# A change to a kernel

A Trainium2 kernel in raw Bass. Each change is traced through the code before it is run; then its result is given, and at the end why.

## The inputs

From the reference program:

~~~python
D_MODEL = 1024
BATCH = 1
SEQ = 512
DEPTH = 2
DEC_BATCH = 8
DEC_SEQ = 1
PAST_LEN = 4096
PAGE_SIZE = 128
A_HEADS = 8
A_NOPE = 64
A_ROPE = 32
A_V = 64
A_Q_LORA = 384
A_KV_LORA = 256
ROPE_BASE = 10000.0
ATT_BLOCK = 128
SM_SCALE = (A_NOPE + A_ROPE) ** -0.5
B_HEADS = 4
B_DK = 128
B_DV = 128
B_CHUNK = 16
C_WIDTH = D_MODEL
C_KERNEL = 3
D_FF = ((8 * D_MODEL // 3 + 127) // 128) * 128
RMS_EPS = 1e-6
N_AB_LAYERS = (DEPTH + 1) // 2
N_C_LAYERS = DEPTH // 2
AB_SPLITS = (A_Q_LORA, A_KV_LORA, A_ROPE, B_HEADS * B_DK, B_HEADS * B_DK, B_HEADS * B_DV, B_HEADS * B_DV)
AB_IN = A_Q_LORA + A_KV_LORA + A_ROPE + 2 * B_HEADS * B_DK + 2 * B_HEADS * B_DV
AB_MIX = A_HEADS * A_V + B_HEADS * B_DV
kernel_name = 'hybrid_mla_hgrn2_shortconv_macaron_step'
_drawn_inputs = setup_inputs
def setup_inputs(seed: int = 0) -> dict:
    key = jax.random.key(seed)
    ks = jax.random.split(key, 24)
    f32 = jnp.float32
    n_pages = PAST_LEN // PAGE_SIZE
    n_pool = (DEC_BATCH * n_pages * 5) // 4
    def w(k, shape, fan_in):
        return jax.random.normal(k, shape, f32) * (fan_in ** -0.5)
    def gain(k, shape):
        return 1.0 + 0.05 * jax.random.normal(k, shape, f32)
    page_table = jax.random.permutation(ks[6], n_pool)[:DEC_BATCH * n_pages].reshape(DEC_BATCH, n_pages).astype(jnp.int32)
    return {
        'x_prompt': jax.random.normal(ks[0], (BATCH, SEQ, D_MODEL), f32),
        'x_sample': jax.random.normal(ks[1], (DEC_BATCH, DEC_SEQ, D_MODEL), f32),
        'cache_ckv': jax.random.normal(ks[2], (N_AB_LAYERS, n_pool, PAGE_SIZE, A_KV_LORA), f32),
        'cache_kpe': jax.random.normal(ks[3], (N_AB_LAYERS, n_pool, PAGE_SIZE, A_ROPE), f32),
        'state_hgrn': 0.5 * jax.random.normal(ks[4], (N_AB_LAYERS, DEC_BATCH, B_HEADS, B_DK, B_DV), f32),
        'state_conv': jax.random.normal(ks[5], (N_C_LAYERS, DEC_BATCH, C_KERNEL - 1, C_WIDTH), f32),
        'page_table': page_table,
        'norm_g': gain(ks[7], (DEPTH, 3, D_MODEL)),
        'final_norm_g': gain(ks[8], (D_MODEL,)),
        'w_ffn_gate': w(ks[9], (DEPTH, 2, D_MODEL, D_FF), D_MODEL),
        'w_ffn_up': w(ks[10], (DEPTH, 2, D_MODEL, D_FF), D_MODEL),
        'w_ffn_down': w(ks[11], (DEPTH, 2, D_FF, D_MODEL), D_FF),
        'w_in_ab': w(ks[12], (N_AB_LAYERS, D_MODEL, AB_IN), D_MODEL),
        'g_q_lora': gain(ks[13], (N_AB_LAYERS, A_Q_LORA)),
        'g_kv_lora': gain(ks[14], (N_AB_LAYERS, A_KV_LORA)),
        'w_uq': w(ks[15], (N_AB_LAYERS, A_Q_LORA, A_HEADS * (A_NOPE + A_ROPE)), A_Q_LORA),
        'w_ukv': w(ks[16], (N_AB_LAYERS, A_KV_LORA, A_HEADS * (A_NOPE + A_V)), A_KV_LORA),
        'hgrn_lower_bound': 0.1 * jax.random.normal(ks[17], (DEPTH + 1, B_HEADS * B_DK), f32),
        'g_hgrn_out': gain(ks[18], (N_AB_LAYERS, B_DV)),
        'w_out_ab': w(ks[19], (N_AB_LAYERS, AB_MIX, D_MODEL), AB_MIX),
        'w_in_c': w(ks[20], (N_C_LAYERS, D_MODEL, 3 * C_WIDTH), D_MODEL),
        'w_conv_c': w(ks[21], (N_C_LAYERS, C_KERNEL, C_WIDTH), C_KERNEL),
        'w_out_c': w(ks[22], (N_C_LAYERS, C_WIDTH, D_MODEL), C_WIDTH),
    }
def setup_inputs(seed=0):
    import zlib
    import numpy as np
    out = dict(_drawn_inputs(seed))
    spreads = {}
    factors = {'cache_ckv': 2.826, 'cache_kpe': 5.191, 'g_q_lora': 8.0}
    for name, (base, spread) in spreads.items():
        noise = np.random.default_rng([zlib.crc32(name.encode()), seed]).standard_normal(out[name].shape)
        drawn = base * np.exp(spread * noise) if base else spread * noise
        out[name] = jnp.asarray(drawn.astype(out[name].dtype))
    for name, factor in factors.items():
        out[name] = (out[name] * factor).astype(out[name].dtype)
    return out
~~~

## The kernel

This version passes the check below. Parts that the changes do not touch are left out, as marked.

~~~python
from contextlib import ExitStack
import numpy as np
import concourse.bass as bass
from concourse import mybir
from concourse.alu_op_type import AluOpType as ALU
F32 = mybir.dt.float32
F32R = mybir.dt.float32r
I32 = mybir.dt.int32
ACT = mybir.ActivationFunctionType
AX = mybir.AxisListType
P = 128
D_MODEL, SEQ, BATCH_D, D_FF = 1024, 512, 8, 2816
NT = SEQ + BATCH_D
# ... lines 14 to 16 left out
HEADS, NOPE, ROPE, VDIM, Q_LORA, KV_LORA = 8, 64, 32, 64, 384, 256
QC, CC = Q_LORA // P, KV_LORA // P
BH, DK = 4, 128
CHUNK = 16
PAGE, PAGES, POOL = 128, 32, 320
SM_SCALE = (NOPE + ROPE) ** -0.5
EPS = 1e-6
NEG = -1e30
# ... lines 25 to 40 left out
    U0[_name], G0[_name] = _u, _g
    _u, _g = _u + _units, _g + _groups
# ... lines 43 to 64 stand in the diff
    with ctx:
        sems = {}
        def S(name):
            if name not in sems:
                sems[name] = ctx.enter_context(nc.semaphore(name))
            return sems[name]
# ... lines 71 to 77 left out
        TOK = NT * 4
# ... lines 79 to 82 left out
        at_t = top[0]
        t1, t2, t3, acc = [tile(n, [P, NT]) for n in ("t1", "t2", "t3", "acc")]
        r = tile("r", [P, NT])
        cst = tile("cst", [P, C_W])
# ... lines 87 to 89 left out
        at_kpe = top[0]
        k_pe = tile("k_pe", [P, NT])
        rope_r = tile("rope_r", [P, NT])
        lb = tile("lb", [P, 4, BH])
        at_h = top[0]
        h_hi = tile("h_hi", [P, KC, NT], F32R)
        h_lo = tile("h_lo", [P, KC, NT], F32R)
        at_a = top[0]
        a_hi = tile("a_hi", [P, FC, NT], F32R)
        a_lo = tile("a_lo", [P, FC, NT], F32R)
        at_e = top[0]
        def tiles_at(start, *specs):
            out = []
            for name, shape, *dt in specs:
                out.append(tile(name, shape, dt[0] if dt else F32, offset=start))
                start += (int(np.prod(shape[1:])) * 4 + 31) // 32 * 32
            assert start <= nc.sbuf_usable_end, (name, start, nc.sbuf_usable_end)
# ... lines 107 to 114 stand in the diff
                                               ("v_t", [P, BLOCKS, HEADS * VDIM]), ("prob", [P, 10, P]), ("prob_t", [P, 10, P]))
        cq_hi, cq_lo, ckv_hi, ckv_lo, squares = tiles_at(
            at_h, ("cq_hi", [P, QC, NT], F32R), ("cq_lo", [P, QC, NT], F32R), ("ckv_hi", [P, CC, NT], F32R),
            ("ckv_lo", [P, CC, NT], F32R), ("squares", [P, 4, NT]))
        st0, st1, v_diag0 = tiles_at(at_h + 10 * TOK, *[(n, [P, BH, P]) for n in ("st0", "st1", "v_diag0")])
# ... lines 120 to 163 stand in the diff
        def split_hi(n0, step=None):
            n = n0 if step is None else n0 + step
            slot = n0 % 3
            nc.scalar.wait_ge(S(f"w_loaded{slot}"), 16 * (n0 // 3 + 1) + (0 if step is None else step.loads))
# ... lines 168 to 182 left out
        def multiply(slot, g, hi, lo, k0, chunks, first, last, wait_chunk=None):
# ... lines 184 to 218 left out
        def chunk_act(res, d, dd, split=True):
# ... lines 220 to 231 left out
        def chunk_dve(res, d, dd, split=True):
# ... lines 233 to 259 left out
        def over(eng, peel, total, per, body, tail=0):
# ... lines 261 to 274 left out
        def tri(b):
            return b * (b + 1) // 2
# ... lines 277 to 311 stand in the diff
                skip_runtime_bounds_check_because="DVE has clamped the entries to the pool")
            return [values[JOB * e:JOB * (e + 1)] for e in range(jobs)]
        @block.sync
        def _(sp):
# ... lines 316 to 329 left out
            sp.dma_start(pages[:], dram["pages"]).then_inc(S("pages_loaded"), 16)
            n_cache = -(-(U0["ab_out"] + 3) // 3) * 3
            stream(3, n_cache)
            sp.wait_ge(S("pages_ready"), 1)
# ... lines 334 to 340 stand in the diff
                    if k % 4 == 0:
# ... lines 342 to 349 stand in the diff
                sp.wait_ge(S("y_ready"), n + 1)
                sp.dma_start(dram["y"][:, n], x[:, n, :]).then_inc(S("y_stored"), 16)
            sp.wait_ge(S("y_stored"), 16 * KC)
        @block.gpsimd
        def _(pool):
# ... lines 355 to 379 left out
            for b in range(BATCH_D):
                pool.wait_ge(S("s_new"), b + 1)
# ... lines 382 to 399 stand in the diff
            pool.dma_start(dram["conv_s"][:, :, 1, :], c_last[:]).then_inc(S("conv_s_stored"), 16)
# ... lines 401 to 405 left out
        def _(act):
# ... lines 407 to 483 left out
            def hgrn():
                def keep(m):
                    act.wait_ge(S("att_mm"), m + 1)
                    if m >= 3:
                        act.wait_ge(S("o_mm"), m - 2)
                    act.activation(kdv[m % 3][:].rearrange("p a d -> p (a d)"), bank[m % 2][:, 0:2 * P], ACT.Copy).then_inc(S("kv_kept"), 1)
# ... lines 490 to 512 left out
                for h in range(BH):
                    for hf in range(2):
                        act.wait_ge(S("o_summed"), 2 * h + hf + 1)
                        act.activation(o_fac[:, h, half[hf]], bank[4 + (2 * h + hf) % 4][:, 0:HALF], ACT.Ln,
                                       bias=cst[:, C_EPS:C_EPS + 1], scale=1.0 / DK).then_inc(S("o_log"), 1)
# ... lines 518 to 530 left out
            def qkv():
                n0 = U0["uq"]
                for h in range(HEADS):
                    for hf in range(2):
# ... lines 535 to 538 left out
                        act.activation(t2[NOPE:NOPE + ROPE, half[hf]], t1[NOPE + ROPE:P, half[hf]], ACT.Copy).then_inc(S("q_moved"), 1)
# ... lines 540 to 562 stand in the diff
                        act.wait_ge(S("max_scaled"), i + 1)
                        if b == 0 and i:
                            act.wait_ge(S("p_transposed"), 3 * i)
                        act.activation(prob[:, tri(b):tri(b + 1), :].rearrange("p a k -> p (a k)"), score_at[b], ACT.Exp,
                                       bias=mx_p[:, 1, b:b + 1], scale=SM_SCALE, accum_out=sum_p[:, 0, b:b + 1]) \
                            .then_inc(S("p_exp"), 1)
                    if 14 <= t < 17:
# ... lines 570 to 574 left out
                        act.activation(prob_t[:, 4 * e:4 * e + size, :].rearrange("p a k -> p (a k)"),
                                       bank[5 + e][:, 0:size * P], ACT.Copy).then_inc(S("pt_kept"), 1)
                    if t == 25:
# ... lines 578 to 619 stand in the diff
                    act.activation(m_hi[rows, i // 2, SEQ:NT], bank[0][rows, i * BATCH_D:(i + 1) * BATCH_D], ACT.Copy) \
# ... lines 621 to 665 left out
        def _(dve):
# ... lines 667 to 774 left out
            def hgrn():
# ... lines 776 to 845 left out
                for b in range(BATCH_D):
# ... lines 847 to 851 left out
                    for h in range(BH):
                        last = dve.scalar_tensor_tensor(s_b[:, h, :], bank[4 + b % 2][:, h * P:(h + 1) * P], k_all[:, h, SEQ + b:SEQ + b + 1],
# ... lines 854 to 874 left out
            def qkv():
# ... lines 876 to 884 left out
                for h in range(HEADS):
# ... lines 886 to 898 left out
                    if h in (2, 5, 7):
# ... lines 900 to 925 stand in the diff
                        dve.wait_ge(S("s_mm"), BLOCKS * i + max(b, 1) + 1)
                        s = score_at[b]
                        dve.tensor_tensor(s[:, b * P:(b + 1) * P], s[:, b * P:(b + 1) * P], causal, ALU.add).then_inc(S("s_masked"), 1)
# ... lines 929 to 942 left out
                    if t == 25:
                        rows = slice(i % 2 * VDIM, (i % 2 + 1) * VDIM)
                        dve.wait_ge(S("oa_hi_done"), i + 1)
                        dve.tensor_tensor(m_lo[rows, i // 2, 0:SEQ], bank[4][rows, :], m_hi[rows, i // 2, 0:SEQ], ALU.subtract) \
# ... lines 947 to 1010 stand in the diff
                    dve.wait_ge(S("oa_hi_done"), 2 * HEADS)
                    dve.tensor_tensor(m_lo[rows, i // 2, SEQ:NT], bank[0][rows, i * BATCH_D:(i + 1) * BATCH_D],
                                      m_hi[rows, i // 2, SEQ:NT], ALU.subtract).then_inc(S("oa_lo_done"), 1)
# ... lines 1014 to 1109 left out
        def _(pe):
# ... lines 1111 to 1185 left out
                def scores(m):
                    h, b = divmod(m, BLOCKS)
                    if m >= 2:
                        pe.wait_ge(S("kv_kept"), m - 1)
                        pe.wait_ge(S("att_masked"), m - 1)
                    nc.tensor.transpose(bank[m % 2][:, 0:P], kd[:, h, o_block(h, b)], ident)
                    nc.tensor.transpose(bank[m % 2][:, P:2 * P], z[:, Z_I + h, o_block(h, b)], ident)
                    mm(bank[m % 2][:, 2 * P:3 * P], ke[:, h, o_block(h, b)], qe[:, h, o_block(h, b)], start=True, stop=True) \
                        .then_inc(S("att_mm"), 1)
# ... lines 1195 to 1301 left out
            def attention():
# ... lines 1303 to 1311 left out
                def own_queries():
                    for c in range(CC):
                        for h in range(HEADS):
                            last = mm(bank[2][:, c * HB + h * BATCH_D:c * HB + (h + 1) * BATCH_D], w_uk[:, h, c * P:(c + 1) * P],
                                      q_t[0:NOPE, h, SEQ:NT], start=True, stop=True)
                    last.then_inc(S("q_lat_mm"), 1)
                def own_scores():
                    pe.wait_ge(S("q_own_ready"), 1)
                    for b in range(BATCH_D):
# ... lines 1321 to 1366 stand in the diff
                        if i:
                            pe.wait_ge(S("pt_kept"), 3 * (i - 1) + max(b, 1))
# ... lines 1369 to 1375 left out
                    if 20 <= t < 20 + BLOCKS:
# ... lines 1377 to 1384 left out
                        if b == BLOCKS - 1:
# ... lines 1386 to 1436 stand in the diff
                    pr_heads = slice(i // 2 * 2, i // 2 * 2 + 2)
# ... lines 1438 to 1470 left out
    both = np.stack([gate, up], axis=1).reshape(-1, P, UNIT)
# ... lines 1472 to 1477 left out
def lay_out(i):
    w_in = i["w_in_ab"][0]
    cuts = np.cumsum([Q_LORA, KV_LORA, ROPE, BH * DK, BH * DK, BH * DK])
    c_q, c_kv, k_pe, q_b, f_b, i_b, g_b = np.split(w_in, cuts, axis=1)
# ... lines 1482 to 1501 left out
    cst = np.zeros((P, C_W), np.float32)
# ... lines 1503 to 1505 left out
    inv = np.power(np.float32(10000.0), -np.arange(0, ROPE, 2, dtype=np.float32) / np.float32(ROPE)).astype(np.float32)
# ... lines 1507 to 1511 left out
    cst[:, C_CAUSAL:C_CAUSAL + P] = np.where(t[None, :] <= t[:, None], 0.0, NEG)
# ... lines 1513 to 1519 stand in the diff
    both = np.concatenate([lat, i["cache_kpe"][0]], axis=2).reshape(POOL, PAGE, SK, SR).transpose(0, 3, 2, 1)
# ... lines 1521 to 1529 left out
OUTS = {"y": (P, KC, NT), "ckv": (P, CC, NT), "k_pe": (ROPE, NT), "state_p": (P, BH, P), "state_s": (BATCH_D, P, BH, P),
        "conv_p": (P, KC, 2), "conv_s": (P, KC, 2, BATCH_D)}
def kernel(**inputs):
# ... lines 1533 to 1542 left out
    y, ckv, k_pe, state_p, state_s, conv_p, conv_s = (got[f"out_{k}"] for k in OUTS)
    y = y.transpose(2, 1, 0).reshape(NT, D_MODEL)
    ckv = ckv.transpose(2, 1, 0).reshape(NT, KV_LORA)
    k_pe = k_pe.T
# ... lines 1547 to 1551 left out
~~~

## The check

Each version is built for the chip and then run in the instruction-level simulator with its race detector on. The run must end, and the outputs must be finite and agree with the reference within bounds. A version can fail by a data race, a semaphore race, a deadlock, NaN or inf, wrong values, a read of memory that it has not written, or a refusal by the build. The simulator fills memory that was never written with NaN and refuses most reads of bytes that still belong to an earlier tile.

## Change 1, to the kernel above

~~~diff
--- before.py
+++ after.py
@@ -43,22 +43,22 @@
 N_UNITS = _u
 BLOCKS = SEQ // P
 CH_BLK = P // CHUNK
-GRP = 4
-N_GRP = PAGES // GRP
-G_ROWS = N_GRP * HEADS
 JOB = 2
 SK = 3
 SR = (KV_LORA + ROPE) // SK
 S_W = SK * P
-S_RING, V_RING, HI_RING = 6, 6, 5
+RING = 8
+COLG = 4
+CG = P // COLG
 JOBS_SEQ = PAGES // JOB
+QUADS = JOBS_SEQ // COLG
 S_JOBS = BATCH_D * JOBS_SEQ
-LAG = JOBS_SEQ + 10
-WINDOW = 3 * (G_ROWS - HEADS) + 2 * HEADS
+S_COLS = PAGES // COLG * PAGE
+LAG = JOBS_SEQ + 8
 assert N_UNITS % 3 == 0
 READS = {"ffn0": 0, "ab": 1, "ffn1": 2, "ffn2": 3, "c": 4, "ffn3": 5}
 FFN_NO = {"ffn0": 0, "ffn1": 1, "ffn2": 2, "ffn3": 3}
-C_IDENT, C_ONES, C_ROPE, C_CAUSAL, C_INTRA, C_CHUNK, C_EPS, C_SEL, C_W = 0, 128, 256, 776, 904, 1032, 1040, 1041, 1057
+C_IDENT, C_ONES, C_ROPE, C_CAUSAL, C_INTRA, C_CHUNK, C_EPS, C_SEL, C_W = 0, 128, 256, 776, 904, 1032, 1040, 1041, 1169
 G_NORM, G_FINAL, G_Q, G_KV, G_LB, G_OUT, G_CONV, G_W = 0, 48, 56, 59, 61, 73, 74, 98
 def build(nc, dram):
     ctx = ExitStack()
@@ -107,8 +107,8 @@
             return out
         m_hi, m_lo = tiles_at(at_a + 28 * TOK, ("m_hi", [P, KC, NT], F32R), ("m_lo", [P, KC, NT], F32R))
         z, = tiles_at(at_a, ("z", [P, AB_UNITS, NT]))
-        k_all, bcum, qe, ke, kd = tiles_at(at_a + 22 * TOK, ("k_all", [P, BH, NT]), ("bcum", [P, BH, SEQ]),
-                                           ("qe", [P, BH, SEQ]), ("ke", [P, BH, SEQ]), ("kd", [P, BH, SEQ]))
+        k_all, bcum, qe, ke, kd, decay = tiles_at(at_a + 22 * TOK, ("k_all", [P, BH, NT]), ("bcum", [P, BH, SEQ]),
+                                           ("qe", [P, BH, SEQ]), ("ke", [P, BH, SEQ]), ("kd", [P, BH, SEQ]), ("decay", [P, BH, SEQ // CHUNK]))
         v_blk = tiles_at(at_a + 26 * TOK, ("v_blk0", [P, CH_BLK, P]), ("v_blk1", [P, CH_BLK, P]))
         o_fac, = tiles_at(at_a + 26 * TOK, ("o_fac", [P, BH, NT]))
         q_t, k_t, v_t, prob, prob_t = tiles_at(at_a, ("q_t", [P, HEADS, NT]), ("k_t", [P, HEADS, SEQ]),
@@ -120,44 +120,36 @@
         st2, st3, v_diag1 = tiles_at(at_e, *[(n, [P, BH, P]) for n in ("st2", "st3", "v_diag1")])
         st, v_diag = [st0, st1, st2, st3], [v_diag0, v_diag1]
         ckv, = tiles_at(at_h + 14 * TOK, ("ckv", [P, CC, NT]))
-        rings = tiles_at(at_h, *[(f"s_raw{i}", [P, JOB, S_W]) for i in range(S_RING)],
-                         *[(f"v_raw{i}", [P, JOB, KV_LORA]) for i in range(V_RING)],
-                         ("o_sb", [P, CC * P]), ("mx_p", [P, 2, BLOCKS]), ("sum_p", [P, 2, BLOCKS]),
-                         ("mx", [P, 1]), ("mx_row", [P, HEADS]), ("mx_rep", [P, G_ROWS]), ("shift", [P, 1]),
-                         ("row_sum", [P, 1]), ("inv0", [P, 1]), ("inv1", [P, 1]), ("own", [P, BATCH_D]),
-                         ("p_own0", [P, 2 * HEADS]), ("p_own1", [P, 2 * HEADS]))
-        s_raw, v_raw = rings[:S_RING], rings[S_RING:S_RING + V_RING]
-        o_sb, mx_p, sum_p, mx, mx_row, mx_rep, shift, row_sum, inv0, inv1, own, p_own0, p_own1 = rings[S_RING + V_RING:]
-        rests = tiles_at(at_h, *[(f"s_rest{i}", [P, JOB, S_W], F32R) for i in range(S_RING)],
-                           *[(f"v_rest{i}", [P, JOB, KV_LORA], F32R) for i in range(V_RING)])
-        rest = {at.name: over_it for at, over_it in zip(rings, rests)}
-        assert (S_RING * JOB * S_W + (V_RING - 1) * JOB * KV_LORA) * 4 < 14 * TOK and at_h + 16 * TOK == at_a
-        inv, p_own = [inv0, inv1], [p_own0, p_own1]
+        *s_raw, v_raw0, v_raw1, mx_p, sum_p, mx_a, mx, shift, row_sum, row_tot, p_ownc, inv0, inv1, mx_row = tiles_at(
+            at_h, *[(f"s_raw{i}", [P, JOB, S_W]) for i in range(RING)], *[(f"v_raw{i}", [P, JOB, KV_LORA]) for i in range(2)],
+            ("mx_p", [P, 2, BLOCKS]), ("sum_p", [P, 2, BLOCKS]),
+            *[(n, [P, 1]) for n in ("mx_a", "mx", "shift", "row_sum", "row_tot", "p_ownc", "inv0", "inv1")], ("mx_row", [P, CG]))
+        assert RING * JOB * S_W * 4 + 2 * JOB * KV_LORA * 4 + 10 * 32 + CG * 4 <= 14 * TOK and at_h + 16 * TOK == at_a
+        inv = [inv0, inv1]
         w_uv, = tiles_at(at_h, ("w_uv", [P, CC, HEADS, VDIM]))
-        s_ring, decay, *kdv_att = tiles_at(
-            at_e, ("s_ring", [P, 2 * CH_BLK, P]), ("decay", [P, BH, SEQ // CHUNK]),
+        s_ring, *kdv_att = tiles_at(
+            at_e, ("s_ring", [P, 2 * CH_BLK, P]),
             *[(f"kdv{i}", [P, 2, P]) for i in range(3)], *[(f"att{i}", [P, P]) for i in range(3)])
         kdv, att = kdv_att[:3], kdv_att[3:]
-        c_hi0, c_hi1, c_hi2, q_win = tiles_at(at_e, ("c_hi0", [P, JOB, S_W], F32R), ("c_hi1", [P, JOB, S_W], F32R),
-                                              ("c_hi2", [P, JOB, S_W], F32R), ("q_win", [P, 2, SK, WINDOW], F32R))
-        c_hi4, ckv_s = tiles_at(at_kpe, ("c_hi4", [P, JOB, S_W], F32R), ("ckv_s", [P, CC, BATCH_D]))
-        c_hi3, self_row, q_s, q_own, o_lat = tiles_at(
-            at_a + (HEADS * (NT + SEQ + BLOCKS * VDIM) + 20 * P) * 4, ("c_hi3", [P, JOB, S_W], F32R), ("self_row", [P, CC * P]),
-            ("q_s", [P, BATCH_D, SK, HEADS]), ("q_own", [P, BATCH_D, CC, HEADS]), ("o_lat", [P, CC, HEADS, BATCH_D]))
-        assert 4 * (HEADS * (NT + SEQ + BLOCKS * VDIM) + 20 * P + JOB * S_W + (CC + SK * HEADS // 16) * P + 2 * P) <= 28 * TOK
-        c_hi = [c_hi0, c_hi1, c_hi2, c_hi3, c_hi4]
-        s_all, s_lo, p_all, p_t0, p_t1 = tiles_at(
-            at_t, ("s_all", [P, GRP * P + 1]), ("s_lo", [P, GRP * P]), ("p_all", [P, GRP * P + 1]),
-            ("p_t0", [P, GRP, N_GRP, 2 * HEADS], F32R), ("p_t1", [P, GRP, N_GRP, 2 * HEADS], F32R))
-        p_t = [p_t0, p_t1]
+        v_raw = [v_raw0, v_raw1] + tiles_at(at_e, *[(f"v_raw{i}", [P, JOB, KV_LORA]) for i in range(2, RING)])
+        ckv_s, o_sb, mx_rep, p_own0, p_own1, own = tiles_at(
+            at_kpe + TOK, ("ckv_s", [P, CC, BATCH_D]), ("o_sb", [P, CC * P]), ("mx_rep", [P, P]), ("p_own0", [P, CG]),
+            ("p_own1", [P, CG]), ("own", [P, BATCH_D]))
+        assert (CC * BATCH_D + CC * P + P + 2 * CG + BATCH_D) * 4 <= TOK
+        p_own = [p_own0, p_own1]
+        self_row, q_s, q_own, o_lat = tiles_at(
+            at_a + (HEADS * (NT + SEQ + BLOCKS * VDIM) + 20 * P) * 4, ("self_row", [P, CC * P]),
+            ("q_s", [P, BATCH_D, SK, CG]), ("q_own", [P, BATCH_D, CC, HEADS]), ("o_lat", [P, CC, HEADS, BATCH_D]))
+        assert 4 * (HEADS * (NT + SEQ + BLOCKS * VDIM) + 20 * P + CC * P + BATCH_D * SK * CG + 2 * P) <= 28 * TOK
+        s_all, p_t = tiles_at(at_t, ("s_all", [P, S_COLS]), ("p_t", [P, S_COLS]))
+        assert 2 * S_COLS * 4 <= 4 * TOK
         s_fin, = tiles_at(at_t, ("s_fin", [P, BH, P]))
         w_uk, = tiles_at(at_a + 36 * TOK, ("w_uk", [NOPE, HEADS, KV_LORA]))
         v_ext, c_tail, c_last = tiles_at(at_a, ("v_ext", [P, 2 + NT]), ("c_tail", [P, KC, 2]), ("c_last", [P, KC, BATCH_D]))
         bank = [ctx.enter_context(nc.psum_tensor(f"bank{i}", [P, 512], F32)) for i in range(8)]
         ident = cst[:, C_IDENT:C_IDENT + P]
         ones = cst[:, C_ONES:C_ONES + P]
-        sel = cst[:, C_SEL:C_SEL + 2 * HEADS]
-        p_turned = bank[3][:, 0:GRP * G_ROWS].rearrange("p (j g h) -> p j g h", j=GRP, h=HEADS)
+        sel = cst[:, C_SEL:C_SEL + P]
         half = [slice(0, HALF), slice(HALF, NT)]
         def pair(g, hf):
             return bank[2 * (g % 3) + hf][:, 0:HALF]
@@ -277,35 +269,18 @@
         score_at = [bank[5][:, 0:P], bank[5][:, P:3 * P], bank[6][:, 0:3 * P], bank[7][:, 0:4 * P]]
         HB = HEADS * BATCH_D
         Q_S_STEPS = SK + 2
-        def s_job(k):
-            return k + max(0, k - LAG)
-        def v_job(k):
-            return k + min(S_JOBS, k + LAG + 1)
-        def place(kind, k):
-            if kind == "s":
-                return "s", s_raw, k, s_job
-            if k % 4 == 3:
-                return "u", v_raw[4:], k // 4, lambda m: v_job(4 * m + 3)
-            return "v", v_raw[:4], k // 4 * 3 + k % 4, lambda m: v_job(m // 3 * 4 + m % 3)
-        def slot_of(kind, k):
-            _, slots, m, _ = place(kind, k)
-            return slots[m % len(slots)]
-        def rest_of(kind, k):
-            return rest[slot_of(kind, k).name]
         def load_job(eng, kind, k, page_numbers):
-            name, slots, m, number = place(kind, k)
-            ring = len(slots)
-            if m >= ring:
-                eng.wait_ge(S("job_done"), number(m - ring) + 1)
+            slots = s_raw if kind == "s" else v_raw
+            if k >= RING:
+                eng.wait_ge(S(f"{kind}_done"), k // COLG - RING // COLG + 1)
             rows, lo, width = (SR, 0, S_W) if kind == "s" else (PAGE, SR * S_W, KV_LORA)
             for j in range(JOB):
-                eng.dma_start(slots[m % ring][0:rows, j, :],
+                eng.dma_start(slots[k % RING][0:rows, j, :],
                               dram["cache"][bass.ds(page_numbers[j], 1), lo:lo + rows * width].rearrange("a (p w) -> (a p) w", w=width)) \
-                    .then_inc(S(f"{name}_loaded{m % ring}"), 16)
-        def pages_loaded(eng, kind, k):
-            name, slots, m, _ = place(kind, k)
-            ring = len(slots)
-            eng.wait_ge(S(f"{name}_loaded{m % ring}"), 16 * JOB * (m // ring + 1))
+                    .then_inc(S(f"{kind}_loaded{k % RING}"), 16)
+        def quad_loaded(eng, kind, q):
+            for j in range(COLG):
+                eng.wait_ge(S(f"{kind}_loaded{(COLG * q + j) % RING}"), 16 * JOB * (COLG * q // RING + 1))
         def page_numbers(eng, k, jobs):
             _, values = nc.values_load_multi_w_load_instructions(
                 pages[0:1, k * JOB:(k + jobs) * JOB], engines=[eng.engine], min_val=0, max_val=POOL - 1,
@@ -334,7 +309,7 @@
             sp.wait_ge(S("v_kept"), BLOCKS)
             sp.wait_ge(S("k_done"), HEADS)
             sp.wait_ge(S("q_ready"), 2 * HEADS)
-            for m in range(2):
+            for m in range(len(st)):
                 sp.wait_ge(S(f"st_stored{m}"), 16 * BATCH_D // len(st))
             for k in range(S_JOBS + LAG):
                 if k < S_JOBS:
@@ -342,8 +317,6 @@
                         numbers = page_numbers(sp, k, 4)
                     load_job(sp, "s", k, numbers[k % 4])
                 if k >= LAG and (k - LAG) % 4 == 3:
-                    if k - LAG < 8:
-                        sp.wait_ge(S("q_s_ready"), Q_S_STEPS)
                     load_job(sp, "v", k - LAG, page_numbers(sp, k - LAG, 1)[0])
             stream(n_cache, N_UNITS)
             for n in range(KC):
@@ -382,18 +355,18 @@
                 pool.dma_start(dram["state_s"][b], st[b % len(st)][:]).then_inc(S(f"st_stored{b % len(st)}"), 16)
                 if 1 <= b and b + 3 < BATCH_D:
                     state_in(b + 3)
-            pool.memset(q_win[:].bitcast(F32), 0.0).then_inc(S("att_cleared"), 1)
-            for b in range(2):
-                pool.memset(p_own[b][:], 0.0).then_inc(S("att_cleared"), 1)
             pool.wait_ge(S("pages_ready"), 1)
             pool.wait_ge(S("v_kept"), BLOCKS)
             pool.wait_ge(S("k_done"), HEADS)
             pool.wait_ge(S("q_ready"), 2 * HEADS)
+            for m in range(len(st)):
+                pool.wait_ge(S(f"st_stored{m}"), 16 * BATCH_D // len(st))
             for k in range(S_JOBS):
                 if k % 4 == 0:
                     numbers = page_numbers(pool, k, 3)
                 if k % 4 < 3:
                     load_job(pool, "v", k, numbers[k % 4])
+            pool.wait_ge(S("s_done"), BATCH_D * QUADS)
             pool.dma_start(w_uv[:], dram["w_uv"]).then_inc(S("w_uv_loaded"), 16)
             pool.wait_ge(S("conv_kept"), 2 * KC)
             pool.dma_start(dram["conv_p"], c_tail[:]).then_inc(S("conv_p_stored"), 16)
@@ -540,23 +513,6 @@
                     if h in (2, 5, 7):
                         prefetch(n0 + (2, 5, 7).index(h))
             def attention():
-                def split(kind, rows, width, k, n):
-                    pages_loaded(act, kind, k)
-                    if n >= HI_RING:
-                        act.wait_ge(S("job_done"), n - HI_RING + 1)
-                    if n == HI_RING - 1:
-                        act.wait_ge(S("own_mm"), 1)
-                        act.wait_ge(S("k_pe_stored"), 16)
-                    act.activation(c_hi[n % HI_RING][0:rows, :, 0:width], slot_of(kind, k)[0:rows], ACT.Copy).then_inc(S("c_hi_done"), 1)
-                def queries(i):
-                    if i == 0:
-                        act.wait_ge(S("att_cleared"), 3)
-                        for m in (2, 3):
-                            act.wait_ge(S(f"st_stored{m}"), 16 * BATCH_D // len(st))
-                        act.wait_ge(S("q_s_ready"), Q_S_STEPS)
-                    if i >= 2:
-                        act.wait_ge(S("job_done"), s_job(JOBS_SEQ * (i - 1) - 1) + 1)
-                    act.activation(q_win[0:SR, i % 2, :, G_ROWS - HEADS:G_ROWS], q_s[0:SR, i], ACT.Copy).then_inc(S("q_win_hi"), 1)
                 def prompt(i, t):
                     if 7 <= t < 11:
                         b = t - 7
@@ -578,42 +534,40 @@
                         rows = slice(i % 2 * VDIM, (i % 2 + 1) * VDIM)
                         act.wait_ge(S("o_a_mm"), i + 1)
                         act.activation(m_hi[rows, i // 2, 0:SEQ], bank[4][rows, :], ACT.Copy).then_inc(S("oa_hi_done"), 1)
+                def keep(i, n):
+                    act.wait_ge(S("s_done"), QUADS * i + 2 * (n + 1))
+                    if i and n == 0:
+                        act.wait_ge(S("p_turned"), 2 * i)
+                    act.activation(s_all[:, 512 * n:512 * (n + 1)], bank[n][:], ACT.Copy).then_inc(S("s_kept"), 1)
                 def softmax(i, d):
-                    if d == 2:
-                        act.wait_ge(S("job_done"), s_job(JOBS_SEQ * (i + 1) - 1) + 1)
-                        if i:
-                            act.wait_ge(S("s_added"), i)
-                        act.activation(s_lo[0:G_ROWS, :], bank[i % 2][G_ROWS:P, :], ACT.Copy).then_inc(S("s_lo_kept"), 1)
+                    if d == 1:
+                        keep(i, 1)
                     if d == 8:
                         act.wait_ge(S("shift_ready"), i + 1)
                         if i:
-                            act.wait_ge(S("p_turned"), i)
-                        act.activation(p_all[0:G_ROWS, :], s_all[0:G_ROWS, :], ACT.Exp, bias=shift[0:G_ROWS, :], scale=SM_SCALE,
-                                       accum_out=row_sum[0:G_ROWS, :]).then_inc(S("s_exp"), 1)
+                            act.wait_ge(S("row_ready"), i)
+                            act.wait_ge(S("self_turned"), i)
+                        act.activation(s_all[:], s_all[:], ACT.Exp, bias=shift[:], scale=SM_SCALE, accum_out=row_sum[:]).then_inc(S("s_exp"), 1)
+                        act.activation(p_ownc[:], own[:, i:i + 1], ACT.Exp, bias=shift[:], scale=SM_SCALE).then_inc(S("s_exp"), 1)
                     if d == 10:
-                        act.wait_ge(S("p_turned"), i + 1)
-                        if i >= 2:
-                            act.wait_ge(S("pv_done"), i - 1)
-                        act.activation(p_t[i % 2][:, :, :, 0:HEADS], p_turned, ACT.Copy).then_inc(S("p_hi_kept"), 1)
-                        act.activation(p_own[i % 2][0:1, 0:HEADS], bank[3][0:1, 256:256 + HEADS], ACT.Copy).then_inc(S("p_hi_kept"), 1)
-                    if d == 13:
+                        act.wait_ge(S("p_turned"), 2 * i + 1)
+                        if i:
+                            act.wait_ge(S("v_done"), QUADS * i)
+                        act.activation(p_t[:, 0:512], bank[3][:], ACT.Copy).then_inc(S("p_t_ready"), 1)
+                    if d == 14:
                         act.wait_ge(S("self_turned"), i + 1)
                         if i:
                             act.wait_ge(S("pv_done"), i)
-                        act.activation(self_row[0:1, :], bank[3][0:1, 0:CC * P], ACT.Copy).then_inc(S("self_kept"), 1)
-                queries(0)
+                        act.activation(p_own[i % 2][0:1, :], bank[3][0:1, 0:CG], ACT.Copy).then_inc(S("self_kept"), 1)
+                        act.activation(self_row[0:1, :], bank[3][0:1, 256:256 + CC * P], ACT.Copy).then_inc(S("self_kept"), 1)
                 for k in range(S_JOBS + LAG):
-                    if k < S_JOBS:
-                        split("s", SR, S_W, k, s_job(k))
                     for i in (k // JOBS_SEQ - 1, k // JOBS_SEQ):
                         if 0 <= i < HEADS:
                             prompt(i, k - i * JOBS_SEQ)
-                    if k >= LAG:
-                        split("v", PAGE, KV_LORA, k - LAG, v_job(k - LAG))
+                    if k < S_JOBS and k % JOBS_SEQ == 11:
+                        keep(k // JOBS_SEQ, 0)
                     if JOBS_SEQ <= k < S_JOBS + JOBS_SEQ:
                         softmax(k // JOBS_SEQ - 1, k % JOBS_SEQ + 1)
-                    if k % JOBS_SEQ == 9 and k // JOBS_SEQ + 1 < BATCH_D:
-                        queries(k // JOBS_SEQ + 1)
                 for i in range(HEADS):
                     rows = slice(i % 2 * VDIM, (i % 2 + 1) * VDIM)
                     act.wait_ge(S("os_a_mm"), 1)
@@ -900,26 +854,19 @@
                         prefetch(n0 + (2, 5, 7).index(h))
                 rotated(2 * HEADS - 1)
             def attention():
+                dve.memset(q_s[:], 0.0).then_inc(S("att_cleared"), 1)
+                dve.memset(own[:], NEG).then_inc(S("att_cleared"), 1)
+                dve.wait_ge(S("att_cleared"), 2)
                 dve.wait_ge(S("q_lat_mm"), 1)
                 for c in range(SK):
                     rows = slice(0, min(SR, KV_LORA - c * SR))
-                    dve.tensor_copy(q_s[rows, :, c, :].rearrange("p b h -> p h b"),
+                    dve.tensor_copy(q_s[rows, :, c, 0:HEADS].rearrange("p b h -> p h b"),
                                     bank[1][rows, c * HB:(c + 1) * HB].rearrange("p (h b) -> p h b", h=HEADS)).then_inc(S("q_s_ready"), 1)
-                dve.tensor_copy(q_s[NOPE:NOPE + ROPE, :, SK - 1, :].rearrange("p b h -> p h b"), q_t[NOPE:NOPE + ROPE, :, SEQ:NT]) \
+                dve.tensor_copy(q_s[NOPE:NOPE + ROPE, :, SK - 1, 0:HEADS].rearrange("p b h -> p h b"), q_t[NOPE:NOPE + ROPE, :, SEQ:NT]) \
                     .then_inc(S("q_s_ready"), 1)
                 dve.wait_ge(S("ckv_stored"), 16)
                 dve.tensor_copy(ckv_s[:], ckv[:, :, SEQ:NT]).then_inc(S("q_s_ready"), 1)
-                dve.memset(s_all[0:G_ROWS, GRP * P:GRP * P + 1], NEG).then_inc(S("own_kept"), 1)
                 causal = cst[:, C_CAUSAL:C_CAUSAL + P]
-                def split(kind, rows, width, k, n):
-                    dve.wait_ge(S("c_hi_done"), n + 1)
-                    dve.tensor_tensor(rest_of(kind, k)[0:rows], slot_of(kind, k)[0:rows], c_hi[n % HI_RING][0:rows, :, 0:width],
-                                      ALU.subtract) \
-                        .then_inc(S("c_lo_done"), 1)
-                def queries(i):
-                    dve.wait_ge(S("q_win_hi"), i + 1)
-                    dve.tensor_tensor(q_win[0:SR, i % 2, :, 2 * G_ROWS - HEADS:2 * G_ROWS], q_s[0:SR, i],
-                                      q_win[0:SR, i % 2, :, G_ROWS - HEADS:G_ROWS], ALU.subtract).then_inc(S("q_win_ready"), 1)
                 def prompt(i, t):
                     if 2 <= t < 6:
                         b = t - 2
@@ -947,64 +894,58 @@
                             .then_inc(S("oa_lo_done"), 1)
                 def softmax(i, d):
                     if d == 3:
-                        dve.wait_ge(S("s_lo_kept"), i + 1)
-                        if i:
-                            dve.wait_ge(S("s_exp"), i)
-                        else:
-                            dve.wait_ge(S("own_kept"), 2)
-                        dve.tensor_tensor(s_all[0:G_ROWS, 0:GRP * P], bank[i % 2][0:G_ROWS, :], s_lo[0:G_ROWS, :], ALU.add).then_inc(S("s_added"), 1)
-                        dve.tensor_copy(s_all[0:HEADS, GRP * P:GRP * P + 1], own[0:HEADS, i:i + 1]).then_inc(S("s_own"), 1)
-                        dve.wait_ge(S("s_added"), i + 1)
-                        dve.wait_ge(S("s_own"), i + 1)
-                        dve.reduce_max(mx[0:G_ROWS, :], s_all[0:G_ROWS, :], AX.X).then_inc(S("mx_taken"), 1)
+                        dve.wait_ge(S("s_kept"), 2 * i + 2)
+                        if i == 0:
+                            dve.wait_ge(S("own_kept"), 1)
+                        dve.reduce_max(mx_a[:], s_all[:], AX.X).then_inc(S("mx_taken"), 1)
+                        dve.wait_ge(S("mx_taken"), 2 * i + 1)
+                        dve.tensor_tensor(mx[:], mx_a[:], own[:, i:i + 1], ALU.max).then_inc(S("mx_taken"), 1)
                     if d == 5:
                         dve.wait_ge(S("mx_turned"), i + 1)
-                        dve.reduce_max(mx_row[0:1, :], bank[3][0:1, 0:G_ROWS].rearrange("p (g h) -> p h g", h=HEADS), AX.X).then_inc(S("mx_copied"), 1)
+                        dve.reduce_max(mx_row[0:1, :], bank[3][0:1, 0:P].rearrange("p (g h) -> p h g", h=CG), AX.X).then_inc(S("mx_copied"), 1)
                         dve.wait_ge(S("mx_copied"), 2 * i + 1)
-                        dve.tensor_copy(mx_rep[0:1, :].rearrange("p (g h) -> p g h", h=HEADS),
-                                        mx_row[0:1, :].unsqueeze(1).to_broadcast([1, N_GRP, HEADS])).then_inc(S("mx_copied"), 1)
+                        dve.tensor_copy(mx_rep[0:1, :].rearrange("p (g h) -> p g h", h=CG),
+                                        mx_row[0:1, :].unsqueeze(1).to_broadcast([1, COLG, CG])).then_inc(S("mx_copied"), 1)
                     if d == 7:
                         dve.wait_ge(S("mx_spread"), i + 1)
-                        dve.tensor_scalar(shift[0:G_ROWS, :], bank[3][0:G_ROWS, 64:65], -SM_SCALE, None, ALU.mult).then_inc(S("shift_ready"), 1)
-                    if d == 10:
-                        dve.wait_ge(S("p_hi_kept"), 2 * i + 2)
-                        dve.tensor_tensor(p_t[i % 2][:, :, :, HEADS:2 * HEADS], p_turned, p_t[i % 2][:, :, :, 0:HEADS], ALU.subtract) \
-                            .then_inc(S("p_t_ready"), 1)
-                        dve.reciprocal(inv[i % 2][0:2 * HEADS, :], bank[3][0:2 * HEADS, 320:321]).then_inc(S("p_t_ready"), 1)
+                        dve.tensor_scalar(shift[:], bank[3][:, P:P + 1], -SM_SCALE, None, ALU.mult).then_inc(S("shift_ready"), 1)
+                    if d == 9:
+                        dve.wait_ge(S("s_exp"), 2 * i + 2)
+                        dve.tensor_tensor(row_tot[:], row_sum[:], p_ownc[:], ALU.add).then_inc(S("row_ready"), 1)
+                    if d == 12:
+                        dve.wait_ge(S("p_turned"), 2 * i + 2)
+                        if i:
+                            dve.wait_ge(S("v_done"), QUADS * i)
+                        dve.tensor_copy(p_t[:, 512:S_COLS], bank[3][:]).then_inc(S("p_t_ready"), 1)
+                    if d == 14:
+                        dve.wait_ge(S("self_turned"), i + 1)
+                        dve.reciprocal(inv[i % 2][:], bank[3][:, P:P + 1]).then_inc(S("inv_ready"), 1)
                 def result(i, e):
                     if e == JOBS_SEQ + 1:
                         dve.wait_ge(S("pv_done"), i + 1)
-                        dve.wait_ge(S("p_t_ready"), 2 * i + 2)
+                        dve.wait_ge(S("inv_ready"), i + 1)
                         if i:
                             dve.wait_ge(S("o_turned"), i)
-                        dve.tensor_scalar(o_sb[0:2 * HEADS, :], bank[2][0:2 * HEADS, 0:CC * P], inv[i % 2][0:2 * HEADS, :], None, ALU.mult) \
-                            .then_inc(S("o_sb_kept"), 1)
-                    if e == JOBS_SEQ + 6:
+                        dve.tensor_scalar(o_sb[:], bank[2][:, 0:CC * P], inv[i % 2][:], None, ALU.mult).then_inc(S("o_sb_kept"), 1)
+                    if e == JOBS_SEQ + 8:
                         dve.wait_ge(S("o_turned"), i + 1)
                         dve.tensor_copy(o_lat[:, :, :, i], bank[3][:, 0:CC * HEADS].rearrange("p (c h) -> p c h", c=CC)).then_inc(S("o_lat_ready"), 1)
-                queries(0)
                 for k in range(S_JOBS + LAG):
-                    if k < S_JOBS:
-                        split("s", SR, S_W, k, s_job(k))
-                        if k == 1:
-                            dve.wait_ge(S("q_lat_mm"), 2)
-                            dve.tensor_copy(q_own[:].rearrange("p b c h -> p c h b"),
-                                            bank[2][:, 0:CC * HB].rearrange("p (c h b) -> p c h b", c=CC, h=HEADS)).then_inc(S("q_own_ready"), 1)
-                        if k == 3:
-                            dve.wait_ge(S("own_mm"), 1)
-                            dve.tensor_copy(own[0:HEADS, :], bank[3][0:HEADS, 0:BATCH_D]).then_inc(S("own_kept"), 1)
+                    if k == 1:
+                        dve.wait_ge(S("q_lat_mm"), 2)
+                        dve.tensor_copy(q_own[:].rearrange("p b c h -> p c h b"),
+                                        bank[2][:, 0:CC * HB].rearrange("p (c h b) -> p c h b", c=CC, h=HEADS)).then_inc(S("q_own_ready"), 1)
+                    if k == 3:
+                        dve.wait_ge(S("own_mm"), 1)
+                        dve.tensor_copy(own[0:HEADS, :], bank[3][0:HEADS, 0:BATCH_D]).then_inc(S("own_kept"), 1)
                     for i in (k // JOBS_SEQ - 1, k // JOBS_SEQ):
                         if 0 <= i < HEADS:
                             prompt(i, k - i * JOBS_SEQ)
-                    if k >= LAG:
-                        split("v", PAGE, KV_LORA, k - LAG, v_job(k - LAG))
                     if JOBS_SEQ <= k < S_JOBS + JOBS_SEQ:
                         softmax(k // JOBS_SEQ - 1, k % JOBS_SEQ + 1)
                     if k >= LAG + JOBS_SEQ:
                         result((k - LAG) // JOBS_SEQ - 1, (k - LAG) % JOBS_SEQ + JOBS_SEQ)
-                    if k % JOBS_SEQ == 9 and k // JOBS_SEQ + 1 < BATCH_D:
-                        queries(k // JOBS_SEQ + 1)
-                for e in range(JOBS_SEQ, JOBS_SEQ + 7):
+                for e in range(JOBS_SEQ, JOBS_SEQ + 9):
                     result(BATCH_D - 1, e)
                 for i in range(HEADS):
                     rows = slice(i % 2 * VDIM, (i % 2 + 1) * VDIM)
@@ -1321,46 +1262,38 @@
                         out = bank[3][0:HEADS, b:b + 1]
                         for c in range(CC):
                             mm(out, q_own[:, b, c, :], ckv_s[:, c, b:b + 1], start=c == 0, stop=False)
-                        last = mm(out, q_s[NOPE:NOPE + ROPE, b, SK - 1, :], k_pe[NOPE:NOPE + ROPE, SEQ + b:SEQ + b + 1], start=False, stop=True)
+                        last = mm(out, q_s[NOPE:NOPE + ROPE, b, SK - 1, 0:HEADS], k_pe[NOPE:NOPE + ROPE, SEQ + b:SEQ + b + 1], start=False, stop=True)
                     last.then_inc(S("own_mm"), 1)
                 pe.wait_ge(S("v_kept"), BLOCKS)
-                def scores(k):
-                    i, e = divmod(k, JOBS_SEQ)
-                    n = s_job(k)
-                    g, at_c = e // 2, e % 2 * JOB * P
-                    hi, lo = c_hi[n % HI_RING], rest_of("s", k)
-                    if e == 0:
-                        pe.wait_ge(S("q_win_ready"), i + 1)
-                        if i == 1:
-                            pe.wait_ge(S("q_s_ready"), Q_S_STEPS)
-                        if i >= 2:
-                            pe.wait_ge(S("s_added"), i - 1)
-                    pe.wait_ge(S("c_lo_done"), n + 1)
-                    win = slice((G_ROWS - HEADS) - HEADS * g, (G_ROWS - HEADS) - HEADS * g + P)
-                    out = bank[i % 2][:, at_c:at_c + JOB * P].rearrange("p (j t) -> p j t", j=JOB)
+                def scores(n):
+                    i, q = divmod(n, QUADS)
+                    if i == 0 and q == 0:
+                        pe.wait_ge(S("q_s_ready"), Q_S_STEPS)
+                    if i and q % 2 == 0:
+                        pe.wait_ge(S("s_kept"), 2 * i - 1 + q // 2)
+                    quad_loaded(pe, "s", n)
                     for c in range(SK):
-                        for moving in (hi, lo):
-                            last = mm(out, q_win[0:SR, i % 2, c, win], moving[0:SR, :, c * P:(c + 1) * P],
-                                      start=e == 0 and c == 0 and moving is hi, stop=e == JOBS_SEQ - 1 and c == SK - 1 and moving is lo)
-                    last.then_inc(S("job_done"), 1)
-                def values(k):
-                    i, e = divmod(k, JOBS_SEQ)
-                    n = v_job(k)
-                    hi, lo = c_hi[n % HI_RING], rest_of("v", k)
-                    out = bank[2][0:2 * HEADS, 0:KV_LORA]
-                    if e == 0:
-                        pe.wait_ge(S("p_t_ready"), 2 * i + 2)
-                        if i:
-                            pe.wait_ge(S("o_sb_kept"), i)
-                    pe.wait_ge(S("c_lo_done"), n + 1)
-                    for j in range(JOB):
-                        g, page = divmod(JOB * e + j, GRP)
-                        for moving in (hi, lo):
-                            last = mm(out, p_t[i % 2][:, page, g, :], moving[:, j, 0:KV_LORA], start=e == 0 and j == 0 and moving is hi, stop=False)
-                    last.then_inc(S("job_done"), 1)
-                    if e == JOBS_SEQ - 1:
-                        pe.wait_ge(S("self_kept"), i + 1)
-                        mm(out, p_own[i % 2][0:1, :], self_row[0:1, :], start=False, stop=True).then_inc(S("pv_done"), 1)
+                        for j in range(COLG):
+                            out = bank[q // 2][CG * j:CG * (j + 1), q % 2 * JOB * P:(q % 2 + 1) * JOB * P].rearrange("p (j t) -> p j t", j=JOB)
+                            last = mm(out, q_s[0:SR, i, c, :], s_raw[(COLG * n + j) % RING][0:SR, :, c * P:(c + 1) * P],
+                                      start=q % 2 == 0 and c == 0, stop=q % 2 == 1 and c == SK - 1)
+                    last.then_inc(S("s_done"), 1)
+                def values(n):
+                    i, q = divmod(n, QUADS)
+                    if q == 0 and i:
+                        pe.wait_ge(S("o_sb_kept"), i)
+                    if q % 2 == 0:
+                        pe.wait_ge(S("p_t_ready"), 2 * i + 1 + q // 2)
+                    quad_loaded(pe, "v", n)
+                    for w in range(JOB):
+                        for j in range(COLG):
+                            at_p = (JOB * q + w) * P + CG * j
+                            last = mm(bank[2][CG * j:CG * (j + 1), 0:KV_LORA], p_t[:, at_p:at_p + CG], v_raw[(COLG * n + j) % RING][:, w, :],
+                                      start=q == 0 and w == 0, stop=q == QUADS - 1 and w == JOB - 1 and j > 0)
+                    last.then_inc(S("v_done"), 1)
+                    if q == QUADS - 1:
+                        pe.wait_ge(S("self_kept"), 2 * i + 2)
+                        mm(bank[2][0:CG, 0:KV_LORA], p_own[i % 2][0:1, :], self_row[0:1, :], start=False, stop=True).then_inc(S("pv_done"), 1)
                 def prompt(i, t):
                     if t < BLOCKS:
                         b = t
@@ -1386,51 +1319,58 @@
                             last.then_inc(S("o_a_mm"), 1)
                 def softmax(i, d):
                     if d == 3:
-                        pe.wait_ge(S("mx_taken"), i + 1)
-                        if i == 0:
-                            pe.wait_ge(S("own_kept"), 2)
+                        pe.wait_ge(S("mx_taken"), 2 * i + 2)
+                        if i:
+                            pe.wait_ge(S("self_kept"), 2 * i)
+                            pe.wait_ge(S("inv_ready"), i)
                         if i >= 2:
                             pe.wait_ge(S("o_lat_ready"), i - 1)
-                        mm(bank[3][0:1, 0:G_ROWS], mx[0:G_ROWS, :], ident[0:G_ROWS, 0:G_ROWS], start=True, stop=True).then_inc(S("mx_turned"), 1)
+                        mm(bank[3][0:1, 0:P], mx[:], ident, start=True, stop=True).then_inc(S("mx_turned"), 1)
                     if d == 5:
                         pe.wait_ge(S("mx_copied"), 2 * i + 2)
-                        mm(bank[3][0:G_ROWS, 64:65], mx_rep[0:1, :], ones[0:1, 0:1], start=True, stop=True).then_inc(S("mx_spread"), 1)
-                    if d == 8:
-                        pe.wait_ge(S("s_exp"), i + 1)
-                        for j in range(GRP):
-                            nc.tensor.transpose(bank[3][:, j * G_ROWS:(j + 1) * G_ROWS], p_all[0:G_ROWS, j * P:(j + 1) * P], ident[0:G_ROWS, 0:G_ROWS])
-                        nc.tensor.transpose(bank[3][0:1, 256:320], p_all[0:G_ROWS, GRP * P:GRP * P + 1], ident[0:G_ROWS, 0:G_ROWS])
-                        mm(bank[3][0:2 * HEADS, 320:321], sel[0:G_ROWS, :], row_sum[0:G_ROWS, :], start=True, stop=True).then_inc(S("p_turned"), 1)
-                    if d == 11:
+                        mm(bank[3][:, P:P + 1], mx_rep[0:1, :], ones[0:1, 0:1], start=True, stop=True).then_inc(S("mx_spread"), 1)
+                    if d in (9, 11):
+                        n = (d - 9) // 2
+                        pe.wait_ge(S("s_exp"), 2 * i + 1)
+                        if n:
+                            pe.wait_ge(S("p_t_ready"), 2 * i + 1)
+                        for j in range(4):
+                            last = nc.tensor.transpose(bank[3][:, j * P:(j + 1) * P], s_all[:, (4 * n + j) * P:(4 * n + j + 1) * P], ident)
+                        last.then_inc(S("p_turned"), 1)
+                    if d == 13:
                         pe.wait_ge(S("p_t_ready"), 2 * i + 2)
+                        pe.wait_ge(S("row_ready"), i + 1)
+                        mm(bank[3][0:1, 0:P], p_ownc[:], ident, start=True, stop=True)
+                        mm(bank[3][:, P:P + 1], sel, row_tot[:], start=True, stop=True)
                         for c in range(CC):
-                            last = nc.tensor.transpose(bank[3][0:1, c * P:(c + 1) * P], ckv_s[:, c, i:i + 1], ident)
+                            last = nc.tensor.transpose(bank[3][0:1, 256 + c * P:256 + (c + 1) * P], ckv_s[:, c, i:i + 1], ident)
                         last.then_inc(S("self_turned"), 1)
                 def result(i, e):
-                    if e == JOBS_SEQ + 4:
+                    if e == JOBS_SEQ + 6:
                         pe.wait_ge(S("o_sb_kept"), i + 1)
-                        pe.wait_ge(S("self_kept"), min(i + 2, BATCH_D))
+                        pe.wait_ge(S("self_kept"), 2 * min(i + 2, BATCH_D))
+                        pe.wait_ge(S("inv_ready"), min(i + 2, BATCH_D))
                         for c in range(CC):
-                            last = mm(bank[3][:, c * HEADS:(c + 1) * HEADS], o_sb[0:2 * HEADS, c * P:(c + 1) * P], sel[0:2 * HEADS, 0:HEADS],
+                            last = mm(bank[3][:, c * HEADS:(c + 1) * HEADS], o_sb[:, c * P:(c + 1) * P], sel[:, 0:HEADS],
                                       start=True, stop=True)
                         last.then_inc(S("o_turned"), 1)
                 for k in range(S_JOBS + LAG):
-                    if k < S_JOBS:
-                        scores(k)
-                        if k == 0:
-                            own_queries()
-                        if k == 2:
-                            own_scores()
+                    if k == 0:
+                        own_queries()
+                    if k == 2:
+                        own_scores()
+                    if k < S_JOBS and k % COLG == COLG - 1:
+                        scores(k // COLG)
                     for i in (k // JOBS_SEQ - 1, k // JOBS_SEQ):
                         if 0 <= i < HEADS:
                             prompt(i, k - i * JOBS_SEQ)
-                    if k >= LAG:
-                        values(k - LAG)
+                    if k >= LAG and (k - LAG) % COLG == COLG - 1:
+                        values((k - LAG) // COLG)
                     if JOBS_SEQ <= k < S_JOBS + JOBS_SEQ:
                         softmax(k // JOBS_SEQ - 1, k % JOBS_SEQ + 1)
                     if k >= LAG + JOBS_SEQ:
                         result((k - LAG) // JOBS_SEQ - 1, (k - LAG) % JOBS_SEQ + JOBS_SEQ)
-                result(BATCH_D - 1, JOBS_SEQ + 4)
+                result(BATCH_D - 1, JOBS_SEQ + 6)
                 pe.wait_ge(S("w_uv_loaded"), 16)
                 pe.wait_ge(S("o_lat_ready"), BATCH_D)
                 for i in range(HEADS):
@@ -1513,7 +1453,7 @@
     cst[:, C_INTRA:C_INTRA + P] = (t[:, None] <= t[None, :]) & (t[:, None] // CHUNK == t[None, :] // CHUNK)
     cst[:, C_CHUNK:C_CHUNK + CH_BLK] = t[:, None] // CHUNK == np.arange(CH_BLK)[None, :]
     cst[:, C_EPS] = EPS
-    cst[:, C_SEL:C_SEL + 2 * HEADS] = t[:, None] % HEADS == np.arange(2 * HEADS)[None, :] % HEADS
+    cst[:, C_SEL:C_SEL + P] = t[:, None] % CG == t[None, :] % CG
     scan = np.broadcast_to((np.arange(SEQ) % CHUNK != 0).astype(np.float32), (P, SEQ))
     x = np.concatenate([i["x_prompt"].reshape(SEQ, D_MODEL), i["x_sample"].reshape(BATCH_D, D_MODEL)])
     lat = i["cache_ckv"][0]
~~~

### Trace

1. Hunks in order.
   - Constants: `RING = 8`, `COLG = 4`, `CG = 32`, `QUADS = 4`, `S_COLS = 1024`, `LAG = 24`, and a wider `C_SEL`.
   - `decay` moves from `at_e` to the end of the `kd` group.
   - `at_h`, `at_e`, `at_kpe + TOK`, the tail of `at_a` and `at_t` are re-laid. The hi/rest tiles and `q_win` go.
   - `load_job` uses `s_done`/`v_done`; `quad_loaded` is new.
   - SP and Pool wait on all four `st_stored`. Pool waits on `s_done` before `w_uv`.
   - ACT gains `keep` and a new softmax. DVE gains memsets, `mx_a`, `row_tot` and `inv_ready`.
   - PE scores and values use four column groups in banks 0, 1 and 2. Bank 3 serves softmax and result.
   - `sel` becomes 128 by 128.

2. Space in `at_h`. s_raw takes 8·3072 = 24576 and v_raw0/1 take 4096, giving 28672. mx_p and sum_p take 64, eight columns 256 and mx_row 128, giving 29120. 14·TOK = 14·2080 = 29120, so the assert holds with equality and `ckv` at 14·TOK is untouched. The thirteen names after `*s_raw` match 2+2+8+1 specs.

3. Other regions.
   - `at_kpe + TOK`: 64+1024+512+128+128+32 = 1888 ≤ 2080; `k_pe` itself stays whole.
   - `at_a` tail: 4·14144 = 56576 ≤ 58240.
   - `at_t`: 8192 ≤ 8320.
   - `at_e`: six v_raw take 12288 and the s_ring group 12800, against 13632 before. `cst` grows from 4256 to 4704, so the known end falls.

4. `decay` now lies at 22·TOK + 41088, up to 42·TOK, which is the end of `m_lo` chunk 5. Could the hgrn output overwrite it while it is needed? Its readers stand in left-out lines. `kd`, just below, already shares `m_lo` chunks, so outputs there come after the chunk work. Nothing printed shows a conflict.

5. Ring reuse. `eng.wait_ge(S(f"{kind}_done"), k // COLG - RING // COLG + 1)`: k=8 waits for 1 (quad 0, slots 0..3), k=12 for 2, k=127 for 30 (quad 29, jobs 116..119, and 119 was in slot 7). `quad_loaded` for q=0 needs 32, for q=2 needs 64, and for q=31 32·(124//8+1) = 512, which is 16 fills. Slots 3 and 7 of v come only from SP, the rest only from Pool. A slot's two DMAs are awaited at full count and the next pair starts only after `done`. No ambiguous wait.

6. First loads over old bytes. s_raw covers st0 and most of st1, and v_raw2.. covers st2, st3 and v_diag1. Both queues now wait `st_stored0..3` ≥ 32. `v_kept`, `k_done` and `q_ready` cover the lora operands and earlier PE work. The removed `q_s_ready` wait on SP protected `ckv`, which no slot covers now. `w_uv` over s_raw0/1 waits `s_done` ≥ 32, the final count.

7. Scores. n=0 at k=3 writes bank 0, columns 0:256, in quadrants j=0..3, with `start` at c=0. n=1 has no start at columns 256:512. The Trainium skill says in its PSUM page that a first matmul clears bits for the whole bank on the written quadrants, so n=1 overwrites at c=0 and adds at c=1,2. n=2,3 do bank 1. Bank reuse: i=1 q=0 waits `s_kept` 1, q=2 waits 2; i=7 waits 13 and 14. These match `keep(i-1,0)` and `keep(i-1,1)`.

8. `q_s` has 32 columns but only 8 heads. `dve.memset(q_s[:], 0.0)` precedes the copies, with `att_cleared` ≥ 2 between. Spare rows score 0, shift 0, exp 1, sum 1024: finite. `own` spare rows are NEG, whose exp is 0. The bytes under `q_s` held `k_all` and `o_fac`, whose last shown uses precede qkv.

9. `own_scores` at k=2 waits only `q_own_ready`, yet reads `q_s` and `ckv_s`. Is that ordered? Those DVE copies stand ahead of the `q_own` copy on the same queue. The vector queue is strict FIFO, and engine-attached increments fire on completion. The read is by PE after that completion, not by a following DVE operation, so the stale same-engine read does not arise.

10. `s_all`. `keep(i,0)` at k=16i+11 waits `p_turned` 2i, whose transposes are issued on PE at k=16i+10. `keep(i,1)` comes at k=16i+16. Reduce waits `s_kept` 2i+2. Exp runs in place after `shift_ready`, with `row_ready` and `self_turned` guarding `row_sum` and `p_ownc`. PE transposes wait `s_exp` 2i+1; row_tot waits 2i+2.

11. Bank 3. d=3 waits `self_kept` 2i, `inv_ready` i and `o_lat_ready` i-1. d=9 follows the shift read through `s_exp`. d=11 waits `p_t_ready` 2i+1, and d=13 waits 2i+2. ACT makes the odd `p_t_ready` and DVE the even, and DVE needs the second transpose, which needs ACT's increment: ordered. result(i,22) at k=16i+46 comes after softmax(i+1,13) at k=16i+44 and waits `self_kept` and `inv_ready` of i+1. The last result is queued behind `o_sb_kept` 8, which DVE issues after the o_lat copy of 6.

12. At d=14 ACT copies `bank[3][0:1, ...]` while DVE runs `dve.reciprocal(inv[i % 2][:], bank[3][:, P:P + 1])`, both released by `self_turned` alone. The skill says simultaneous reads of one bank and quadrant by two engines raise a collision on the chip. This is a real exposure. No write is involved and the bytes are disjoint. Kept hgrn code has ACT read bank[m%2] after `att_mm`, and PE waits separately for `kv_kept` and `att_masked`; the DVE lines are left out. The point stays open as the main risk.

13. Values. Block 2q+w of `p_t`, columns 32j.., belongs to job 4q+j page w, as scores placed it (column 256q+128w). V comes from slot (4n+j)%8, page w. j=0 is left open and closed by the `p_own` matmul after `self_kept` 2i+2. `p_t` rewrites wait `v_done` 4i, and the bank 2 restart waits `o_sb_kept` i. `sel` sums four rows of equal index mod 32, and own counts once.

14. Deadlock. values(4i) on PE is at k=16i+27, softmax d=11 at 16i+26, ACT d=10 at 16i+25 needing values(4i-1) at 16i+23. That needs `self_kept` 2i from ACT at 16i+13, which needs PE at 16i+12 and pv_done at 16i+7. SP at loop k needs PE work about eight steps older. The tail result calls cover e=16..24 and PE e=22. No cycle.

15. Legality. The operands are plain fp32 on both sides, outputs start at partitions 0/32/64/96 with M=32, K is 96, 128 or 1, and moving width is at most 256. PSUM is touched only by PE, ACT and DVE.

16. No certain fault follows from the printed lines. The riskiest new access is the d=14 pair of reads, with no ordering line, followed by the unseen readers of `decay`. The early `own_scores` read is closed by `pe.wait_ge(S("q_own_ready"), 1)`. The forecast is a pass.

Verdict before the run: it passes the check (chance of passing: 79 in 100).

### Result

The version failed with a data race.

~~~text
PsumBankConflict: PSUM bank conflict (core 0): Activation READ(bank3) and the earlier DVE READ(bank3) both use PSUM bank 3, partitions 0-31, and nothing orders them: the earlier instruction is DVE instruction #708 and engine Activation is only synchronized with DVE instructions through #707.
Prior Instruction I-8943 : DVE Reciprocal wait:S[self_turned]>=1 out=[dt.float32@sb_inv0_122_set:[[1, 128], [1, 1]]] in=[dt.float32@bank3_set+128:[[512, 128], [1, 1]]]  update:S[inv_ready]++1
Current Instruction I-5650 : ACT Activation wait:S[self_turned]>=1 out=[dt.float32@sb_p_own0_142_set:[[32, 1], [1, 32]]] in=[dt.float32@bank3_set:[[512, 1], [1, 32]], 0, 1, 0] func=ActivationFunctionType.Copy  update:S[self_kept]++1
~~~

## Trying a fix

Step 12 found this fault. DVE #708 is the reciprocal at `bank3_set+128`, ACT I-5650 the `p_own0` copy. Both wait only `self_turned` at least 1, and ACT knows DVE through #707. ACT must also wait for `inv_ready`; the reciprocal needs nothing from ACT, so that order is the cheaper.

~~~diff
--- before.py
+++ after.py
@@ -557,4 +557,5 @@
                     if d == 14:
                         act.wait_ge(S("self_turned"), i + 1)
+                        act.wait_ge(S("inv_ready"), i + 1)
                         if i:
                             act.wait_ge(S("pv_done"), i)
~~~

`inv_ready` at i+1 counts the completed reciprocal, so both ACT copies follow it, and PE already waits for both before rewriting bank 3. DVE reaches the reciprocal without the `self_kept` pair of this round, so no cycle appears. The bank 3 reads at d=10 and d=12 are chained through PE. The run stopped in round 0, before the first result, so the remaining risk is a hidden fault in later rounds or in left-out lines. Chance of passing: 85 in 100.

The patched version passed the check.

The pass confirms that ACT's wait for `inv_ready` removes the conflict; the patched version was not run on a chip. The patch cures the fault and gives up only the overlap of the two reads, which was the fault. The older `self_turned` wait is now implied. A DVE wait for `self_kept` 2i + 2 before the reciprocal would be another place. "Cheaper" in the try rests on no timing. Its "needs nothing from ACT" holds only for the `d == 14` copies: through `row_ready` and `p_t_ready` the reciprocal does follow earlier ACT work of the same round.

## Why change 1 failed

The deciding rule is in the message and in the Trainium skill's page on PSUM: two engines may not access one bank and quadrant at once, even for two reads of disjoint columns.

The fault can show on a chip if the two reads overlap in time: that page reports a collision error and mostly wrong data when ScalarE and VectorE reads overlap.

In the original kernel DVE waited `p_hi_kept` 2i + 2 before its subtract and reciprocal, so ACT's `d == 10` reads of bank 3 were over.

The trace in hindsight. Step 12 found the exact pair, quoted the reciprocal and cited the right rule, then set against it "No write is involved and the bytes are disjoint". Neither helps: the rule it had just stated covers read with read, and it works by bank and quadrant, not by bytes. The step then turned to `att_mm` code that could not decide this pair and left the point open. Step 16 repeated that the pair has "no ordering line", yet wrote "No certain fault" and forecast a pass.

The printed code settled it. The later PE waits on `self_kept` and `inv_ready` hold back PE alone and do not order the two reads against each other. The removed `p_hi_kept` wait was a further sign, and no step listed it as lost. The patched version supplies the missing order with one line.

The byte sums of steps 2 to 4 and the trip counts of steps 5, 11 and 14 hold on a recount.

To carry over. When a change lets two engines access one PSUM bank, reads included, look for an order between the accesses: a wait of one on the other's increment, or a chain of waits through a third engine, as PE gives between `d == 10` and `d == 12`. Two waits on the same PE increment give none. Disjoint columns and the absence of a write do not replace it where they share a 32-partition quadrant.
